# A change to a kernel

A Trainium2 kernel in Tile. Each change is traced through the code before it is run; then its result is given, and at the end why.

## The inputs

From the reference program:

~~~python
D_MODEL = 1024
BATCH = 1
SEQ = 256
DEPTH = 1
CHUNK = 64
Q_BLOCK = 128
ATT_HEADS = 8
ATT_HEAD_DIM = 64
ATT_WIDTH = ATT_HEADS * ATT_HEAD_DIM
IDX_HEADS = 8
IDX_DIM = 64
TOPK_MAX = 256
REL_BUCKETS = 32
REL_MAX_DIST = 1024
CONV_CH = 512
CONV_WIDTH = 31
N_BRANCH = 2
PEER_HEADS = 8
N_KEYS = 128
N_EXPERTS = N_KEYS * N_KEYS
PEER_QDIM = 256
PEER_HALF = PEER_QDIM // 2
PEER_TOPK = 16
PEER_TOKEN_BLOCK = 128
PLE_DIM = 256
EPS = 1e-6
IN_WIDTHS = (ATT_WIDTH, ATT_WIDTH, ATT_WIDTH, IDX_HEADS * IDX_DIM, IDX_DIM, IDX_HEADS, 2 * CONV_CH, N_BRANCH * D_MODEL)
IN_TOTAL = 3 * ATT_WIDTH + IDX_HEADS * IDX_DIM + IDX_DIM + IDX_HEADS + 2 * CONV_CH + N_BRANCH * D_MODEL
CTX_LEN = 256
GRID_W = 64
D_MIX = D_MODEL
D_CONV = D_MIX // 2
D_RWKV = D_MIX - D_CONV
RWKV_HEAD = 64
RWKV_HEADS = D_RWKV // RWKV_HEAD
W_LORA = 64
A_LORA = 64
G_LORA = 128
N_DIR = 2
D_FF = ((8 * D_MODEL // 3 + 127) // 128) * 128
PROJ = 3 * D_CONV + 3 * D_RWKV + W_LORA + A_LORA + G_LORA
def setup_inputs(seed=0):
    out = dict(first_inputs(seed))
    for name, value in second_inputs(seed + 1).items():
        if name != "x":
            out[name + "_2"] = value
    return out
def setup_inputs(seed=0):
    import zlib
    import numpy as np
    out = dict(_drawn_inputs(seed))
    spreads = {}
    factors = {'rel_bias': 3.026,
     'b_gate': 5.868,
     'q_norm_g': 3.935,
     'k_norm_g': 4.287,
     'conv_ln_b': 3.869,
     'ple_norm_g': 6.212,
     'ctx_2': 8.0,
     'c_ctx_2': 8.0,
     'ada_b_2': 4.541,
     'rw_w0_2': 3.631,
     'rw_w_up_2': 8.0,
     'rw_a0_2': 2.868,
     'rw_k_k_2': 24.172,
     'rw_k_a_2': 8.0,
     'rw_ln_g_2': 5.931,
     'rw_ln_b_2': 64.0,
     'ffn_conv_b_2': 40.77,
     'norm2_g_2': 3.113}
    for name, (base, spread) in spreads.items():
        noise = np.random.default_rng([zlib.crc32(name.encode()), seed]).standard_normal(out[name].shape)
        drawn = base * np.exp(spread * noise) if base else spread * noise
        out[name] = __import__('jax').numpy.asarray(drawn.astype(out[name].dtype))
    for name, factor in factors.items():
        out[name] = (out[name] * factor).astype(out[name].dtype)
    return out
~~~

## The kernel

This version passes the check below. Parts that the changes do not touch are left out, as marked.

~~~python
import math
from contextlib import ExitStack
from itertools import chain, cycle
import numpy as np
import concourse.bass as bass
import concourse.tile as tile
from concourse import mybir
from concourse._compat import with_exitstack
import concourse._compat as _compat
def _warn_once_fixed(msg, *args, **kwargs):
    pass
_compat.warn_once_per_call_stack = _warn_once_fixed
# ... lines 13 to 22 left out
OP = mybir.AluOpType
AX = mybir.AxisListType
PSUM = bass.MemoryType.PSUM
# ... lines 26 to 28 left out
H = 8
# ... lines 30 to 35 left out
CH = 64
HB = CH // 2
NCH = 128 // CH
NEG = -3.0e38
GONE = -3.3e38
_C = {}
_off = 0
for _n, _w in (("ident2", 64), ("chunk", NCH), ("nmb_0", 128), ("nmb_1", 128),
               ("nmx_0", 128), ("nmx_1", 128), ("mst_0", 128), ("mst_1", 128), ("min_0", 128), ("min_1", 128),
               ("ones", 1), ("iota", 50)):
    _C[_n] = (_off, _w)
    _off += _w
NCST = _off
# ... lines 49 to 64 left out
_off = 0
for _n, _w in (("ffn", D), ("final", D), ("gate", 2 * D),
               ("lng", 512)):
    _R[_n] = (_off, _w)
    _off += _w
NROW = _off
@with_exitstack
def block_kernel(ctx: ExitStack, tc: tile.TileContext, I, out):
    nc = tc.nc
    def pool(name, bufs=1, space=None, stack=ctx, side="left"):
        kw = {"reuse_waits": "tile", "side": side} if space is None else {"space": space}
        return stack.enter_context(tc.tile_pool(name=name, bufs=bufs, **kw))
    ps = pool("ps", space=PSUM)
    pers = pool("pers")
    cur = {}
    def use_stage(p, r=4, hi=0, every=0, tags=("wr",)):
        cur["w"] = (p, r, hi, every, tags)
        cur.setdefault("n", 0)
    sm = pool("sm")
    dr = pool("dr", space=DRAM)
    def bank(tag="mm", bufs=4, shape=(128, 512), name=None):
        return ps.tile(list(shape), F32, tag=tag, bufs=bufs, name=name or tag)
    def tp_bank():
        return bank("tp", 2)
    x = pers.tile([128, NT, D], F32, name="x")
    ident = pers.tile([128, 128], F32, name="ident")
    cst = pers.tile([128, NCST], F32, name="cst")
    vec = pers.tile([128, NVEC], F32, name="vec")
    nc.sync.dma_start(out=x[:, 0], in_=I["x"][:128, :])
    nc.sync.dma_start(out=ident, in_=I["ident"])
    nc.sync.dma_start(out=vec, in_=I["vec"])
    def C(n):
        o, w = _C[n]
        return cst[:, o:o + w]
# ... lines 99 to 104 stand in the diff
    sqrt0 = pers.tile([128, 1], F32, name="sqrt0")
    nc.scalar.activation(sqrt0, epsc[:, 0:1], AF.Sqrt)
    def row(p, n, tag=None, o=0, w=None, bufs=1, t=None):
        ro, rw = _R[n]
        w = w or rw
        if t is None:
            t = p.tile([128, w], F32, tag=tag or "row_" + n, name="row_" + n, bufs=bufs)
        src = I["rows"]
        nc.sync.dma_start(out=t, in_=bass.AP(tensor=src.tensor, offset=src.offset + ro + o, ap=[[0, 128], [1, w]]))
        return t
    rows4 = pers.tile([4, 512], F32, name="rows4")
    def spread(n):
        i = ROWS4.index(n)
        p = bank()
        nc.tensor.matmul(p, ident[:4, i:i + 1].to_broadcast([4, 128]), rows4, start=True, stop=True)
        return p
    def split(h, l, src):
        nc.scalar.activation(h, src, AF.Copy)
        nc.vector.tensor_tensor(l, src, h.bitcast(F32), op=OP.subtract)
    def stage(src, n=1024, to=None):
        wst, nr, nh, every, tags = cur["w"]
        cur["n"] += 1
        w = wst.tile([128, 1024], F32, tag=tags[cur["n"] % len(tags)], bufs=nr, name="wr") if to is None else to
        nc.sync.dma_start(out=w[:, :n], in_=src)
        if not nh:
            return w,
        wh, wl = [wst.tile([128, 1024], F32R, tag=i, bufs=nh, name=i) for i in ("wh", "wl")]
        nc.scalar.activation(wh[:, :n], w[:, :n], AF.Copy)
        e = nc.gpsimd if cur["n"] * every % 4 < every else nc.vector
        e.tensor_tensor(wl[:, :n], w[:, :n], wh[:, :n].bitcast(F32), op=OP.subtract)
        return wh, wl
    def parts(a, b):
        return [(a[0], b[0])] if len(a) == 1 else [(a[0], b[0]), (a[0], b[1]), (a[1], b[0])]
    def times(o, x_j, w_j, start, stop):
# ... lines 139 to 141 left out
    def lin2(X, nk, srcs, tiles, done, ncol=512, kper=2, tag="mm"):
        acc = {t: bank(tag, 4 if tag == "mm" else 2) for t in tiles}
        for s, src in enumerate(srcs):
            w = stage(src, kper * ncol)
            for j in range(kper):
                kc = s * kper + j
                w_j = [a[:, j * ncol:(j + 1) * ncol] for a in w]
                for i, t in enumerate(tiles):
                    x_j = [a[:, kc, i * 128:(i + 1) * 128] for a in X]
# ... lines 151 to 153 left out
    def lin1(X, src, T, o):
        w = stage(src)
        for kc in range(8):
            times(o, [a[:, kc * 128:(kc + 1) * 128] for a in w], [a[:, kc, :T] for a in X], kc == 0, kc == 7)
    def whole(p, tag, nk=8, T=256):
        return p.tile([128, nk, T], F32, tag=tag, name=tag),
    def hl(p, tag, nk=8, T=256):
        h = p.tile([128, nk, T], F32R, tag=tag + "h", name=tag + "h")
        l = p.tile([128, nk, T], F32R, tag=tag + "l", name=tag + "l")
        return h, l
    def transpose_into(X, src, c0, n=8, k0=0):
        for g in range(0, n, 4):
            m = min(4, n - g)
            p = tp_bank()
            for j in range(m):
                nc.tensor.transpose(p[:, j * 128:(j + 1) * 128], src[:, (g + j) * 128:(g + j + 1) * 128], ident)
            pv = p[:, :m * 128].rearrange("p (k t) -> p k t", k=m)
            nc.scalar.activation(X[0][:, k0 + g:k0 + g + m, c0:c0 + 128], pv, AF.Copy)
    def heads(a):
        return a.rearrange("p (h d) -> p h d", h=H)
    def v4(p):
        return p.rearrange("p (b t) -> p b t", b=4)
    def to_bank(src, n=4):
        p = tp_bank()
        for j in range(n):
            nc.tensor.transpose(p[:, j * 128:(j + 1) * 128], src(j), ident)
# ... lines 180 to 188 left out
    HALF = [slice(0, 512), slice(512, D)]
# ... lines 190 to 212 left out
    def diag_of(r):
        d = sm.tile([128, 128], F32, tag="diag", name="diag")
        nc.vector.tensor_scalar(d, ident, r, None, op0=OP.mult)
        return d
    def norm_T(src, g, X, c0=0, shift=None, diag=None, p_=None):
        for q in range(0, 8, 4):
            p = tp_bank()
            for j in range(4):
                b = src[:, (q + j) * 128:(q + j + 1) * 128]
                if diag is None:
                    nc.tensor.transpose(p[:, j * 128:(j + 1) * 128], b, ident)
                else:
                    nc.tensor.matmul(p[:, j * 128:(j + 1) * 128], b, diag, start=True, stop=True)
            o = [t[:, q:q + 4, c0:c0 + 128] for t in X]
            w = o[0] if len(o) == 1 else junk(p_).rearrange("p (k t) -> p k t", k=4) if p_ else None
            for k in range(4):
                pk, gk = p[:, k * 128:(k + 1) * 128], g[:, q + k:q + k + 1]
                if w is None:
                    end = nc.scalar.activation(o[0][:, k], pk, AF.Copy, scale=gk).ins
# ... lines 232 to 236 left out
                elif shift is None:
                    end = nc.scalar.activation(w[:, k], pk, AF.Copy, scale=gk).ins
                else:
                    end = nc.scalar.activation(w[:, k], pk, AF.Identity, scale=gk, bias=shift[:, k:k + 1]).ins
            if w is not None and len(o) == 2:
                if q:
                    end = nc.scalar.activation(o[0], w, AF.Copy).ins
# ... lines 244 to 247 left out
    def halves(p, tag="hn", bufs=2):
        return [p.tile([128, 512], F32, tag=tag, name=tag, bufs=bufs) for _ in range(2)]
    mod = dr.tile([48, 128], F32, name="mod")
    scv = pers.tile([128, 8, 2], F32, name="scv")
    mcol = pers.tile([128, 2, 6, 8], F32, name="mcol")
    def ada_out(p_, j, n, products, tag):
        p = bank(tag, 4 if tag == "mm" else 2)
# ... lines 255 to 260 left out
        if part in (2, 5):
            nc.tensor.transpose(p[:4, 128:256], mcol[:, 0, part, k0:k0 + 4], ident)
            mt = p_.tile([4, 128], F32, tag="adat", name="adat")
# ... lines 264 to 269 left out
    def ada(p_, j):
        w = []
        for kp in range(4):
            w.append(p_.tile([128, 2, 512], F32, tag="wada", bufs=WADA, name="wada"))
# ... lines 274 to 278 left out
        ada_out(p_, j, 2, products, "mm")
# ... lines 280 to 290 left out
    sv = pg.tile([128, NT, H, 2, TOPK], F32, name="sv")
    si = pg.tile([128, NT, H, 2, TOPK], F32, name="si")
# ... lines 293 to 301 left out
    def subkeys_one(t, sc):
        for c in range(2):
            p = bank()
# ... lines 305 to 308 left out
            nc.scalar.activation(qp, p[:, :128], AF.Copy)
            p = bank()
            last = nc.tensor.matmul(p[:, :128], qp, sk0[:, c], start=True, stop=True).ins
            end = nc.scalar.activation(sc[:, c * 128:(c + 1) * 128], p[:, :128], AF.Copy).ins
        return last, end
    def subkeys(h):
        qp = pa.tile([128, 2, 256], F32, tag="qp", name="qp", bufs=2)
        for c in range(2):
            p = bank()
            lin1(h2T, I["w_peer_q"][2 * h + c], 256, p[:, :256])
            nc.scalar.activation(qp[:, c], p[:, :256], AF.Copy)
# ... lines 320 to 322 left out
        for t in range(NT):
            p = bank()
# ... lines 325 to 327 left out
            nc.scalar.activation(sc[t], p[:, :256], AF.Copy)
        return sc
    def best(t, h, sc):
        for c in range(2):
            s = sc[:, c * 128:(c + 1) * 128]
            iu = sm.tile([128, TOPK], U32, tag="iu", name="iu", bufs=2)
            for r in range(2):
                v8 = sv[:, t, h, c, r * 8:(r + 1) * 8]
                nc.vector.max(out=v8, in_=s)
                nc.vector.max_index(out=iu[:, r * 8:(r + 1) * 8], in_max=v8, in_values=s)
                if r == 0:
                    nc.vector.match_replace(out=s, in_to_replace=v8, in_values=s, imm_value=GONE)
# ... lines 340 to 349 left out
    def pairs(t, h, eng):
        cs = pg.tile([128, NCAND], F32, tag="cs", name="cs", bufs=2)
        ci = pg.tile([128, NCAND], F32, tag="ci", name="ci", bufs=2)
        for dst, src in ((cs, sv), (ci, si)):
            a, b = src[:, t, h, 0], src[:, t, h, 1]
            for o, i, m, w in strips:
                eng.tensor_tensor(dst[:, o:o + m * w].rearrange("p (m w) -> p m w", m=m),
                                  a[:, i:i + m, None].to_broadcast([128, m, w]),
                                  b[:, None, :w].to_broadcast([128, m, w]), op=OP.add)
        return cs, ci
    def route(t, h, cs, ci, early=0):
# ... lines 361 to 363 left out
        for r in range(2):
            v8 = ts[:, r * 8:(r + 1) * 8]
            nc.vector.max(out=v8, in_=cs)
            nc.vector.max_index(out=tj[:, r * 8:(r + 1) * 8], in_max=v8, in_values=cs)
            if r == 0:
                nc.vector.match_replace(out=cs, in_to_replace=v8, in_values=cs, imm_value=GONE)
# ... lines 370 to 372 left out
        for e0, e1 in ((0, early), (early, TOPK)) if early else ((0, TOPK),):
            n = e1 - e0
            oh = pg.tile([128, TOPK, NCAND], F32, tag="oh", name="oh")[:, :n]
            nc.vector.tensor_tensor(oh, C("iota")[:, None, :].to_broadcast([128, n, NCAND]),
                                    tjf[:, e0:e1, None].to_broadcast([128, n, NCAND]), op=OP.is_equal)
            nc.vector.tensor_tensor(oh, oh, ci[:, None, :].to_broadcast([128, n, NCAND]), op=OP.mult)
            nc.vector.tensor_reduce(ef[:, e0:e1], oh, op=OP.add, axis=AX.X)
            done = nc.vector.tensor_copy(eidx[t, h][:, e0:e1], ef[:, e0:e1]).ins
        return ts, done
    def weigh(t, h, ts, _=None):
# ... lines 383 to 389 left out
    with ExitStack() as st:
# ... lines 391 to 401 left out
        def load_bias(t):
            S = 128 * (t + 1)
            b = p1.tile([128, H, S], F32, tag="bias", name="bias", bufs=1)
            a = brd[:, :]
            nc.sync.dma_start(out=b, in_=bass.AP(tensor=a.tensor, offset=a.offset + 128 - t * 128,
                                                 ap=[[1, 128], [512, H], [1, S]]))
# ... lines 408 to 421 left out
        def head_norm_T(dst, gcol):
            def done(t, p):
# ... lines 424 to 426 left out
                nc.vector.tensor_reduce(ss, sq.rearrange("p (h d) -> p h d", h=H), op=OP.add, axis=AX.X)
                r = rstd_of(sm, ss, 8, 1.0 / 64, epsc[:, 0:1], "rstd8")
                qn = p1.tile([128, 512], F32, tag="qn", name="qn", bufs=2)
                nc.vector.tensor_tensor(qn.rearrange("p (h d) -> p h d", h=H),
                                        p.rearrange("p (h d) -> p h d", h=H),
                                        r[:, :, None].to_broadcast([128, H, 64]), op=OP.mult)
                tr = tp_bank()
                for j in range(4):
                    nc.tensor.transpose(tr[:, j * 128:(j + 1) * 128], qn[:, j * 128:(j + 1) * 128], ident)
                nc.scalar.activation(dst[:, :, t * 128:(t + 1) * 128], tr.rearrange("p (k t) -> p k t", k=4),
                                     AF.Copy, scale=gcol)
            return done
        def qi_done(t, p):
            qn = p1.tile([128, 512], F32, tag="qn", name="qn", bufs=2)
            nc.scalar.activation(qn, p, AF.Copy)
            tr = tp_bank()
            for j in range(4):
                nc.tensor.transpose(tr[:, j * 128:(j + 1) * 128], qn[:, j * 128:(j + 1) * 128], ident)
            nc.vector.tensor_copy(qiT[:, :, t * 128:(t + 1) * 128], tr.rearrange("p (k t) -> p k t", k=4))
        def ki_done(t, p):
            ki = p1.tile([128, 128], F32, tag="ki", name="ki")
            nc.scalar.activation(ki, p[:, :128], AF.Copy)
            nc.vector.tensor_copy(wi[:, t], p[:, 128:136])
            tr = tp_bank()
            nc.tensor.transpose(tr[:, :128], ki, ident)
            nc.scalar.activation(kiT[:, t * 128:(t + 1) * 128], tr[:, :128], AF.Copy)
        W = I["w_att"]
        both = [0, 1]
# ... lines 455 to 457 left out
        def index(t):
            S = 128 * (t + 1)
            score = p1.tile([128, 256], F32, tag="score", name="score", bufs=1)
            for g in range(2):
                for s in range(2):
                    p = bank("ac", 2)
                    for b in range(2):
                        nc.tensor.matmul(p[:, b * S:(b + 1) * S],
                                         qiT[s * 64:(s + 1) * 64, 2 * g + b, t * 128:(t + 1) * 128],
                                         kiT[s * 64:(s + 1) * 64, :S], start=True, stop=True)
                    rl = p1.tile([128, 512], F32, tag="rl", name="rl", bufs=2)
                    nc.scalar.activation(rl[:, :2 * S], p[:, :2 * S], AF.Relu)
                    for b in range(2):
                        h = 2 * (2 * g + b) + s
                        r = rl[:, b * S:(b + 1) * S]
                        if h == 0:
                            nc.vector.tensor_scalar(score[:, :S], r, wi[:, t, 0:1], None, op0=OP.mult)
                        else:
                            nc.vector.scalar_tensor_tensor(score[:, :S], r, wi[:, t, h:h + 1], score[:, :S],
                                                           op0=OP.mult, op1=OP.add)
            nc.vector.scalar_tensor_tensor(score[:, :S], score[:, :S], idx_scale, vis[:, t, :S],
                                           op0=OP.mult, op1=OP.add)
            work = p1.tile([128, 256], F32, tag="work", name="work", bufs=1)
            m8 = sm.tile([128, 8], F32, tag="m8", name="m8", bufs=2)
            cur = score
            for _ in range(8):
                nc.vector.max(out=m8, in_=cur[:, :S])
                nc.vector.match_replace(out=work[:, :S], in_to_replace=m8, in_values=cur[:, :S], imm_value=GONE)
                cur = work
            negm = p1.tile([128, 256], F32, tag="negm", name="negm", bufs=2)
            nc.vector.tensor_tensor(negm[:, :S], work[:, :S], score[:, :S], op=OP.is_equal)
            nc.vector.tensor_scalar(negm[:, :S], negm[:, :S], -1.0e30, None, op0=OP.mult)
            NM[t] = negm
        def attention(t):
            S = 128 * (t + 1)
            load_bias(t)
            negm = NM[t]
            lg = p1.tile([128, H, S], F32, tag="lg", name="lg")
            for g in range(2):
                for s in range(2):
                    p = bank("ac", 2)
                    for b in range(2):
                        h = 2 * (2 * g + b) + s
                        o = p[:, b * S:(b + 1) * S]
                        nc.tensor.matmul(o, flip, bias[t][:, h], start=True, stop=False)
                        nc.tensor.matmul(o, qT[s * 64:(s + 1) * 64, 2 * g + b, t * 128:(t + 1) * 128],
                                         kT[s * 64:(s + 1) * 64, 2 * g + b, :S], start=False, stop=True)
                    nc.vector.tensor_tensor(lg[:, 4 * g + s:4 * g + s + 3:2, :],
                                            p[:, :2 * S].rearrange("p (s k) -> p s k", s=2),
                                            negm[:, None, :S].to_broadcast([128, 2, S]), op=OP.add)
            nmx = sm.tile([128, 8], F32, tag="nmx", name="nmx")
            nc.vector.tensor_reduce(nmx, lg, op=OP.max, axis=AX.X, negate=True)
            se = sm.tile([128, 8], F32, tag="se", name="se")
            for h in range(H):
                nc.scalar.activation(lg[:, h], lg[:, h], AF.Exp, bias=nmx[:, h:h + 1], accum_out=se[:, h:h + 1])
            nc.vector.reciprocal(se, se)
            po = bank("ac", 2)
            for h in range(H):
                tr = tp_bank()
                for j in range(t + 1):
                    nc.tensor.transpose(tr[:, j * 128:(j + 1) * 128], lg[:, h, j * 128:(j + 1) * 128], ident)
                pT = p1.tile([128, 256], F32, tag="pT", name="pT", bufs=2)
                nc.scalar.activation(pT[:, :S], tr[:, :S], AF.Copy)
                for j in range(t + 1):
                    nc.tensor.matmul(po[:, h * 64:(h + 1) * 64], pT[:, j * 128:(j + 1) * 128],
                                     vt[:, j, h * 64:(h + 1) * 64], start=j == 0, stop=j == t)
            ot = p1.tile([128, 512], F32, tag="qn", name="ot", bufs=2)
            nc.vector.tensor_tensor(ot.rearrange("p (h d) -> p h d", h=H), po.rearrange("p (h d) -> p h d", h=H),
                                    se[:, :, None].to_broadcast([128, H, 64]), op=OP.mult)
# ... lines 527 to 532 stand in the diff
        nc.sync.dma_start(out=vis, in_=I["vis"])
        flip = p1.tile([128, 128], F32, name="flip")
        nc.sync.dma_start(out=flip, in_=I["flip"])
        qg8 = p1.tile([128, 1], F32, name="qg8")
        nc.vector.tensor_scalar(qg8, V1("qg"), 0.125, None, op0=OP.mult)
        for t in range(NT):
            index(t)
        ohb = p1.tile([32, 512], F32, tag="sq", name="ohb", bufs=2)
        nc.sync.dma_start(out=ohb, in_=I["oh"])
        rb = p1.tile([32, 8], F32, name="rb")
        nc.sync.dma_start(out=rb, in_=I["rel_bias"])
        pb = bank()
        nc.tensor.matmul(pb[:8, :], rb, ohb, start=True, stop=True)
        brel = p1.tile([8, 512], F32, tag="qn", name="brel", bufs=2)
        nc.vector.tensor_copy(brel, pb[:8, :])
        brd = dr.tile([8, 512], F32, name="brd")
        nc.sync.dma_start(out=brd, in_=brel)
        u = p1.tile([128, 4, TAPS - 1 + 256], F32, tag="u", name="u")
        nc.vector.memset(u[:, :, :TAPS - 1], 0.0)
        for j in range(4):
            p = bank()
            lin1(hT, I["w_glu"][2 * j], 256, p[:, :256])
            lin1(hT, I["w_glu"][2 * j + 1], 256, p[:, 256:])
            sg = pA.tile([128, 256], F32, tag="sg", name="sg", bufs=2)
            nc.scalar.activation(sg, p[:, 256:], AF.Sigmoid)
            nc.vector.tensor_tensor(u[:, j, TAPS - 1:], p[:, :256], sg, op=OP.mult)
        lin2(hT, 8, [W[4 * 0 + s] for s in range(4)], both, head_norm_T(qT, qg8))
        lin2(hT, 8, [W[4 * 1 + s] for s in range(4)], both, head_norm_T(kT, V1("kg")))
        lin2(hT, 8, [W[4 * 2 + s] for s in range(4)], both,
             lambda t, p: nc.scalar.activation(vt[:, t], p, AF.Copy))
        for t in range(NT):
            attention(t)
        sc2 = scv.rearrange("p k s -> p (k s)")
        nc.scalar.activation(sc2, V("c"), AF.Sigmoid)
# ... lines 567 to 583 left out
        pm = bank()
        for j in range(4):
            nc.tensor.matmul(pm[:, :256], mean, yc[:, j], start=j == 0, stop=j == 3)
        nc.vector.tensor_tensor(yc, yc, pm[:, None, :256].to_broadcast([128, 4, 256]), op=OP.subtract)
        sqc = p1.tile([128, 4, 256], F32, tag="u", name="sqc")
        nc.scalar.activation(sqc, yc, AF.Square)
        pm = bank()
# ... lines 591 to 595 left out
        nc.vector.tensor_tensor(yc, yc, rc[:, None, :].to_broadcast([128, 4, 256]), op=OP.mult)
# ... lines 597 to 605 left out
        for n in range(2):
            sl = slice(n * 512, (n + 1) * 512)
# ... lines 608 to 626 left out
        def add_out(t, tag):
            for n in range(2):
                p = bank(tag, 4 if tag == "mm" else 2)
# ... lines 630 to 668 left out
    def experts(t, h, pacc):
        last = h == H - 1 and t == NT - 1
# ... lines 671 to 673 left out
        for g, width in groups:
# ... lines 675 to 690 left out
            for n in range(width):
                nc.scalar.activation(dg_[:, n:n + 1], dots[:, n:n + 1], AF.Copy,
# ... lines 693 to 695 left out
            if h == H - 1 and g == groups[-1 - last][0]:
# ... lines 697 to 699 left out
            for n in range(g, g + width):
# ... lines 701 to 703 left out
                if n in to_pe and not (h == H - 1 and n >= TOPK - 2):
                    dg = pg.tile([128, 128], F32, tag="dg", name="dg", bufs=2)
                    nc.scalar.activation(dg, ident, AF.Copy, scale=c)
                    for q in range(2):
                        nc.tensor.matmul(pacc[q], dg, v[:, q * 512:(q + 1) * 512],
                                         start=first and n == to_pe[0], stop=h == H - 1 and n == TOPK - 4)
                else:
                    for q in HALF if last and n == TOPK - 1 else [slice(0, D)]:
# ... lines 712 to 719 left out
    for t in range(NT):
# ... lines 721 to 723 left out
        pacc = [bank("ac", 2) for _ in range(2)]
        for h in range(H):
# ... lines 726 to 731 left out
            else:
                for g in range(h + 1 if h else 0, min(h + 2, H)):
                    with tc.issue_after(unit_end[H + g - LEAD]):
                        weigh(1, g, *route(1, g, *pairs(1, g, nc.gpsimd)))
            unit_end.append(experts(t, h, pacc))
            if t == 0:
                if h == 0:
                    sc01 = pe.tile([128, 256], F32, tag="sc0", name="sc01")
                    subkeys_one(1, sc01)
                    best(1, 0, sc01)
                if h == ADA:
                    for j in range(4):
                        ada(pa, j)
                for g in AHEAD.get(h, ()):
                    best(1, g, sc[g][1])
    sA.close()
    def ada_row(p_, j):
        acc = p_.tile([128, 512], F32, tag="acc", name="acc")
        yield
        for kp in range(4):
            w = p_.tile([128, 1024], F32, tag="wada", bufs=2, name="wada")
            nc.sync.dma_start(out=w, in_=I["ada"][4 * j + kp])
            for jj in range(2):
                kc = 2 * kp + jj
                wv, c = w[:, jj * 512:(jj + 1) * 512], scv[:, kc, 0:1]
                if kc == 0:
                    nc.scalar.activation(acc, wv, AF.Copy, scale=c)
                else:
                    nc.vector.scalar_tensor_tensor(acc, wv, c, acc, op0=OP.mult, op1=OP.add)
            yield
        def products(p, b):
            nc.tensor.matmul(p, acc[:, b * 128:(b + 1) * 128], C("ones"), start=True, stop=True)
        ada_out(p_, j, 1, products, "ac")
    def mrow(p, part, tag):
        t = p.tile([128, D], F32, tag=tag, name=tag)
# ... lines 767 to 777 stand in the diff
        wT = p_.tile([65, T], F32, tag="wT", name="wT")
        aT_ = p_.tile([65, T], F32, tag="aT", name="aT")
        nc.vector.memset(wT[64:65, :], 1.0)
        nc.vector.memset(aT_[64:65, :], 1.0)
        nc.scalar.activation(wT[:64, :], p[:64, :T], AF.Tanh)
        nc.scalar.activation(aT_[:64, :], p[64:, :T], AF.Copy)
        gT = None
        if need_g:
            p = bank()
            lin1(X, I["w_lora"][1], T, p[:, :T])
            gT = p_.tile([128, T], F32, tag="gT", name="gT")
            nc.scalar.activation(gT, p[:, :T], AF.Sigmoid)
        return wT, aT_, gT
    def norm_kk(p_, k, kk, sfx=""):
        sq = p_.tile([128, 512], F32, tag="e" + sfx, name="sq", bufs=2)
        nc.vector.tensor_tensor(kk, k, spread("kk"), op=OP.mult)
        nc.scalar.activation(sq, kk, AF.Square)
        ss = sm.tile([128, 8], F32, tag="ss8", name="ss8", bufs=2)
        nc.vector.tensor_reduce(ss, heads(sq), op=OP.add, axis=AX.X)
        nc.vector.tensor_scalar(ss, ss, 1e-24, None, op0=OP.max)
        r = sm.tile([128, 8], F32, tag="rstd8", name="rstd8", bufs=2)
        nc.scalar.activation(r, ss, AF.Sqrt)
        nc.vector.reciprocal(r, r)
        nc.vector.tensor_tensor(heads(kk), heads(kk), r[:, :, None].to_broadcast([128, H, 64]), op=OP.mult)
        return kk
    def scan_local(p_, d, wT, aT_, c0, k, v, kk, r, out, sfx=""):
        def t512(tag, bufs=1):
            return p_.tile([128, 512], F32, tag=tag + sfx, name=tag, bufs=bufs)
        def t4(tag, bufs=1):
            return t512(tag, bufs).rearrange("p (b t) -> p b t", b=4)
        up = []
        for i in range(2):
            u_ = t512("hat", 2)
            nc.sync.dma_start(out=u_[:65], in_=I["lora_up"][d, :, i])
            up.append(u_[:65])
        p = bank()
        nc.tensor.matmul(p, wT[:, c0:c0 + 128], up[0], start=True, stop=True)
        sg = t512("sg")
        nc.scalar.activation(sg, p, AF.Sigmoid)
        p = bank()
        nc.tensor.matmul(p, aT_[:, c0:c0 + 128], up[1], start=True, stop=True)
        a = t512("a")
        nc.scalar.activation(a, p, AF.Sigmoid)
        yield
        kd = t512("kd")
# ... lines 823 to 826 left out
        for b in range(4):
            nc.tensor.matmul(pw[:, b * NCH:(b + 1) * NCH], sg[:, b * 128:(b + 1) * 128], C("chunk"),
                             start=True, stop=True)
        wC = sm.tile([128, 4, NCH], F32, tag="wC", name="wC", bufs=2)
        nc.scalar.activation(wC.rearrange("p b c -> p (b c)"), pw[:, :4 * NCH], AF.Exp, scale=-DECAY)
        def cumul(mask):
            p = bank()
            nc.tensor.matmul(p, C(mask), sg, start=True, stop=True)
            return p
        def ex(p, sign):
            e = t512("e", 2)
            nc.scalar.activation(e, p, AF.Exp, scale=sign * DECAY)
            return e
        def featT(src, tag, eng):
            p = to_bank(lambda j: src[:, j * 128:(j + 1) * 128])
            o = t4(tag)
            if eng == 0:
                nc.scalar.activation(o, v4(p), AF.Copy)
            else:
                nc.vector.tensor_copy(o, v4(p))
            return o
        pI = cumul(f"min_{d}")
        e = ex(pI, 1)
        bh = t512("hat", 2)
        nc.vector.tensor_tensor(bh, a, e, op=OP.mult)
        bT = featT(bh, "bT", 1)
        kh = t512("hat", 2)
        nc.gpsimd.tensor_tensor(kh, kd, e, op=OP.mult)
        kT_ = featT(kh, "kT", 0)
        yield
        if r is not None:
            e = ex(pI, -1)
            rt = t512("hat", 2)
            nc.vector.tensor_tensor(rt, r, e, op=OP.mult)
            rT = featT(rt, "rT", 1)
            yield
        e = t512("e", 2)
        nc.vector.tensor_tensor(e, pI, sg, op=OP.subtract)
        nc.scalar.activation(e, e, AF.Exp, scale=-DECAY)
        R = p_.tile([128, 2, 512], F32, tag="R" + sfx, name="R")
        nc.vector.tensor_tensor(R[:, 0], kk, e, op=OP.mult)
        KT = featT(R[:, 0], "KT", 0)
        yield
        e = ex(cumul(f"mst_{1 - d}"), -1)
        kW, nbW = t512("kW"), t512("nbW")
        nc.gpsimd.tensor_tensor(kW, kd, e, op=OP.mult)
        nc.vector.scalar_tensor_tensor(nbW, a, -1.0, e, op0=OP.mult, op1=OP.mult)
        yield
        X = p_.tile([128, 2, 512], F32, tag="X" + sfx, name="X")
        RQ = y = None
        if r is not None:
            RQ = t4("RQ")
            y = t512("yl")
        cyc = {("q", 0): [("q", 5 if sfx else 4)], ("q", 1): [("e", 2), ("hat", 2), ("sg", 1), ("e", 2), ("hat", 2)],
               ("T", 0): [("T", 3)], ("T", 1): [("kd", 1), ("a", 1), ("KT", 1)]}
        def parity(par):
            o = par * 64
            cnt = {"q": 0, "T": 0}
            def tb(kind):
# ... lines 886 to 970 stand in the diff
        MN = []
        for c in range(NCH):
            MN.append(t4("q", 5 if sfx else 4))
            rs = slice(c * CH, (c + 1) * CH)
            dW = p_.tile([128, 4, 64], F32, tag="dW" + sfx, name="dW")
            nc.gpsimd.tensor_tensor(dW, C("ident2")[:, None, :].to_broadcast([128, 4, 64]),
                                    wC[:, :, c:c + 1].to_broadcast([128, 4, 64]), op=OP.mult)
            p = bank()
            for h in range(H):
                o, b = (h % 2) * 64, h // 2
                hs = slice(h * 64, (h + 1) * 64)
                nc.tensor.matmul(p[o:o + 64, b * 128:b * 128 + 64], X[rs, 0, hs], nbW[rs, hs],
                                 start=True, stop=True)
                q = p[o:o + 64, b * 128 + 64:(b + 1) * 128]
                nc.tensor.matmul(q, kW[rs, hs], v[rs, hs], start=True, stop=False)
                nc.tensor.matmul(q, nbW[rs, hs], X[rs, 1, hs], start=False, stop=True)
            nc.vector.tensor_tensor(MN[c][:, :, :64], v4(p)[:, :, :64], dW, op=OP.add)
            nc.scalar.activation(MN[c][:, :, 64:], v4(p)[:, :, 64:], AF.Copy)
            yield
        out += [MN, RQ, y]
    def together(*gens):
        gens = list(gens)
        while gens:
            for g in list(gens):
                if next(g, gens) is gens:
                    gens.remove(g)
            yield
    def run(*gens):
        for _ in together(*gens):
            pass
    def scan(*args, **kw):
        o = []
        run(scan_local(*args, o, **kw))
        return o
    def scan_state(p_, d, P, MN, RQ=None, y=None, out=None, tag="tp"):
        order = range(NCH) if d == 0 else range(NCH - 1, -1, -1)
        py = [bank(tag, 4 if tag == "mm" else 2) for _ in range(2)] if RQ is not None else None
        for c in order:
            if RQ is not None:
                for h in range(H):
                    o, b = (h % 2) * 64, h // 2
                    nc.tensor.matmul(py[h % 2][c * CH:(c + 1) * CH, b * 64:(b + 1) * 64],
                                     RQ[o:o + 64, b, c * CH:(c + 1) * CH], P[o:o + 64, b], start=True, stop=True)
            Pn = p_.tile([128, 4, 64], F32, tag=f"P{d}", name="P", bufs=2)
            if P is None:
                nc.gpsimd.tensor_copy(Pn, MN[c][:, :, 64:])
            else:
                p = bank()
                for h in range(H):
# ... lines 1020 to 1025 left out
            yield
        if RQ is not None:
# ... lines 1028 to 1039 left out
    with ExitStack() as st:
# ... lines 1041 to 1049 left out
        wT, aT_, _ = lora(pr, hcT, 256, False)
        for j, o in ((4, kc_), (5, vc_)):
            lin2(hcT, 8, [W2[4 * j + s] for s in range(4)], both,
                 lambda t, p, o=o: nc.scalar.activation(o[:, t], p, AF.Copy))
    with ExitStack() as st:
# ... lines 1055 to 1057 left out
        for d in range(2):
            P = None
            for t in ((0, 1), (1, 0))[d]:
                MN, _, _ = scan(px, d, wT, aT_, t * 128, kc_[:, t], vc_[:, t], kk_[t], None)
# ... lines 1062 to 1070 left out
    MN_d = [dtile(f"MN{c}", (128, 512)) for c in range(NCH)]
# ... lines 1072 to 1077 left out
    def front(t, pq, then):
        es = [pr.tile([128, 512], F32, tag=n, name="ple_e") for n in ("e", "cc")]
        if t == 0:
# ... lines 1081 to 1083 left out
            def ple(n):
                def done(t_, p):
                    e = es[n] if t_ == 0 else pr.tile([128, 512], F32, tag="s", name="ple_e")
                    nc.scalar.activation(e, p, AF.Copy)
# ... lines 1088 to 1095 left out
        X = whole(pq, "X", T=128)
        with tc.issue_after(norm_T(x[:, t], V("ple"), X)):
# ... lines 1098 to 1100 left out
        for n in range(2):
# ... lines 1102 to 1111 left out
            lin2(X, 8, [I["w_ple_gate"][4 * n + s] for s in range(4)], [t], done)
# ... lines 1113 to 1115 left out
        X = whole(pr, "Xh", T=128)
# ... lines 1117 to 1119 left out
        norm_end[t] = norm_T(x[:, t], g_x, X, 0, s_x, diag, pq)
        wT, aT_, gT = lora(pr, X, 128, True)
        gup = pr.tile([128, 512], F32, tag="s", name="gup")
        nc.sync.dma_start(out=gup, in_=I["g_up"])
        p = bank()
        nc.tensor.matmul(p, gT, gup, start=True, stop=True)
        gg = pr.tile([128, 512], F32, tag="e", name="gg")
        nc.scalar.activation(gg, p, AF.Copy)
# ... lines 1128 to 1131 left out
        def proj(j, done):
            lin2(X, 8, [W2[4 * j + s] for s in range(4)], [t], done)
        def cp(o):
            return lambda t_, p: nc.scalar.activation(o, p, AF.Copy)
# ... lines 1136 to 1140 left out
        proj(4, cp(k))
        proj(5, cp(v))
        proj(3, cp(r))
        def rest():
            cc = pr.tile([128, 512], F32, tag="cc", name="cc")
            u_ = pr.tile([128, 512], F32, tag="e", name="u_")
            proj(1, cp(cc))
            yield
            proj(2, lambda t_, p: nc.vector.tensor_tensor(u_, p, cc, op=OP.mult))
            yield
            featT_out(u_, U_d[t])
            yield
            cbs = pr.tile([128, 512], F32, tag="cc", name="cbs")
            proj(0, cp(cbs))
            yield
            featT_out(cbs, CB_d[t])
            yield
# ... lines 1158 to 1161 left out
            nc.vector.tensor_reduce(s8, heads(bo), op=OP.add, axis=AX.X)
            b2 = pr.tile([128, 512], F32, tag="s", name="b2")
            nc.vector.tensor_tensor(heads(b2), heads(v), s8[:, :, None].to_broadcast([128, H, 64]), op=OP.mult)
            nc.vector.tensor_tensor(b2, b2, spread("lnb"), op=OP.add)
            nc.sync.dma_start(out=BO_d[t], in_=b2)
            yield
# ... lines 1168 to 1174 left out
    def scans0(rest, kk, k, v, r, wT, aT_):
        n = 0
        def go(g):
            nonlocal n
            for _ in g:
# ... lines 1180 to 1182 left out
        with ExitStack() as st:
            pq = pool("ps0", stack=st)
            norm_kk(pq, k, kk)
            for d in range(2):
                o, P = [], []
                go(scan_local(pq, d, wT, aT_, 0, k, v, kk, r, o))
                MN, RQ, y = o
                if d == 1:
                    for c in range(NCH):
                        nc.sync.dma_start(out=MN_d[c], in_=flat(MN[c]))
                    nc.sync.dma_start(out=RQ_d, in_=flat(RQ))
                else:
                    go(scan_state(pq, d, state[d], MN, RQ, y, out=P))
# ... lines 1196 to 1198 left out
    class Early:
        names = ("e", "hat", "sg", "a", "kd", "bT", "kT", "rT", "KT", "R")
        tags = tuple(n + d for n in names for d in "01")
        def __init__(self, early):
            self.early, self.late = early, None
            for d in "10":
                for n in self.names:
                    w = 1024 if n == "R" else 512
                    early.tile([128, w], F32, tag=n + d, name=n, bufs=2 if n in ("e", "hat") else 1)
        def tile(self, *args, **kw):
            return (self.early if kw["tag"] in self.tags else self.late).tile(*args, **kw)
    def backward(pq, kk, k, v, r, wT, aT_, ys):
        o, P = [], []
        yield from scan_local(pq, 1, wT, aT_, 0, k, v, kk, r, o, sfx="1")
        yield from scan_state(pq, 1, state[1], *o, out=P)
        nc.gpsimd.tensor_copy(ys[1], o[2])
        B = back
        yield from scan_state(pq, 1, P[0], [v4(b_) for b_ in B[:NCH]], v4(B[NCH]), ys[0])
    def forward(pq, kk, k, v, r, wT, aT_, ys):
        o = []
        yield from scan_local(pq, 0, wT, aT_, 0, k, v, kk, r, o, sfx="0")
        yield from scan_state(pq, 0, state[0], *o, tag="mm")
# ... lines 1221 to 1237 left out
    two = Early(pool("ps1", stack=st))
    norm_kk(two, k, kk, "1")
    scans = [f(two, kk, k, *feats, ys) for f in (backward, forward)]
    for _ in range(4):
# ... lines 1242 to 1251 left out
    for b_, src in zip(back, MN_d + [RQ_d]):
# ... lines 1253 to 1262 left out
    two.late = pool("ps2", stack=sR, side="right")
    fill = chain(*[ada_row(px, j) for j in range(4, 12)])
    for _ in range(BACK):
        next(scans[0])
    steps = 0
    while next(scans[1]) != "solved":
        next(scans[0], None)
        with tc.issue_after(norm_end[1]):
            for _ in range(FILL):
# ... lines 1272 to 1310 left out
    def group_norm(t):
        y = yy[:, t * 512:(t + 1) * 512]
        s8 = sm.tile([128, 8], F32, tag="ss8", name="s8", bufs=2)
        nc.vector.tensor_reduce(s8, heads(y), op=OP.add, axis=AX.X)
        nc.vector.tensor_scalar(s8, s8, 1.0 / 64, None, op0=OP.mult)
        nc.vector.tensor_tensor(heads(y), heads(y), s8[:, :, None].to_broadcast([128, H, 64]), op=OP.subtract)
# ... lines 1317 to 1319 left out
        nc.vector.tensor_reduce(s8, heads(sq), op=OP.add, axis=AX.X)
        r8 = rstd_of(sm, s8, 8, 1.0 / 64, epsc[:, 1:2], "rstd8")
        nc.vector.tensor_tensor(heads(y), heads(y), r8[:, :, None].to_broadcast([128, H, 64]), op=OP.mult)
# ... lines 1323 to 1327 left out
    po = {(t, n): bank("ac", 2) if t == 0 else bank() for t in range(NT) for n in range(2)}
# ... lines 1329 to 1350 left out
    pd = {(t, n): (bank("ac", 2) if n == 0 else bank("tp", 2)) for t in range(NT) for n in range(2)}
    fw = V("fw").rearrange("p (j k) -> p j k", j=NFF)
    fb = V("fb")
    def up(j):
        p = bank()
# ... lines 1356 to 1380 left out
    def down(jobs):
        ws = []
        for i, (j, *_) in enumerate(jobs):
            use_stage(pw if i < 3 else w5, 3, 3, every=3)
            ws.append(stage(I["ffn_down"][j]))
        for t in range(NT):
            for (j, *aa), w in zip(jobs, ws):
# ... lines 1388 to 1416 left out
def _cols(v):
    return np.ascontiguousarray(v.reshape(-1, 128).T)
def _constants():
    f = np.float32
    c = np.zeros((128, NCST), f)
    def put(n, a):
        o, w = _C[n]
        c[:, o:o + w] = a
    i = np.arange(128)
    put("ident2", (i[:, None] % 64) == np.arange(64)[None, :])
    s, t = i[:, None], i[None, :]
    same = (s // CH) == (t // CH)
    lo, up = [s <= t, s >= t], [s < t, s > t]
    put("chunk", (i[:, None] // CH) == np.arange(NCH)[None, :])
    half = (s // HB) == (t // HB)
    for d in range(2):
        put(f"nmb_{d}", -1.0 * (half & up[d]))
        put(f"nmx_{d}", -1.0 * (same & ~half & up[d]))
        put(f"mst_{d}", 1.0 * (same & up[d]))
        put(f"min_{d}", 1.0 * (same & lo[d]))
# ... lines 1437 to 1448 left out
def host_arrays(inp):
# ... lines 1450 to 1452 left out
    A["ident"] = np.eye(128, dtype=f)
    A["cst"], A["oh"], A["vis"], A["flip"] = _constants()
# ... lines 1455 to 1475 left out
    put("cw", g["conv_w"][0][:, 0, :].T.reshape(4, 128, TAPS).transpose(1, 0, 2))
# ... lines 1477 to 1479 left out
    put("sw", g["conv_a_w_2"][0].T.reshape(4, 128, 3).transpose(1, 0, 2))
    put("fw", g["ffn_conv_w_2"][0].reshape(9, -1).T.reshape(NFF, 128, 9).transpose(1, 0, 2))
# ... lines 1482 to 1498 left out
    A["pT"] = g["p"][0, 0].T.reshape(2, 128, 256).transpose(1, 0, 2)
# ... lines 1500 to 1513 left out
def kernel(**inputs):
# ... lines 1515 to 1518 left out
    for name, a in host_arrays(inputs).items():
        arrays["in_" + name] = a
        args[name] = nc.dram_tensor("in_" + name, a.shape, mybir.dt.from_np(a.dtype), kind="ExternalInput").ap()
    out = nc.dram_tensor("out_0", (256, D), F32, kind="ExternalOutput").ap()
# ... lines 1523 to 1526 left out
~~~

## The check

Each version is built for the chip and then run in the instruction-level simulator with its race detector on. The run must end, and the outputs must be finite and agree with the reference within bounds. A version can fail by a data race, a semaphore race, a deadlock, NaN or inf, wrong values, a read of memory that it has not written, or a refusal by the build. The simulator fills memory that was never written with NaN and refuses most reads of bytes that still belong to an earlier tile. Tile gives a tile its slot at its first write; tiles of one tag take their slots in the order in which the code first writes them, while other ready work may be reordered; a deadlock over slots is found when the kernel is built.

## Change 1, to the kernel above

~~~diff
--- before.py
+++ after.py
@@ -99,6 +99,13 @@
     def V(n):
         o, w = _V[n]
         return vec[:, o:o + w]
+    cmask = pers.tile([128, 8, CH], F32, name="cmask")
+    def chunk_masks():
+        o, _ = _C["nmb_0"]
+        a = cst[:, o:o + 1024].rearrange("p (m t) -> p m t", m=8)
+        for c in range(NCH):
+            r = slice(c * CH, (c + 1) * CH)
+            nc.gpsimd.tensor_copy(cmask[r], a[r, :, r])
     epsc = pers.tile([128, 2], F32, name="epsc")
     nc.vector.memset(epsc[:, 0:1], EPS)
     nc.vector.memset(epsc[:, 1:2], GN_EPS)
@@ -527,6 +534,7 @@
             transpose_into(aT, ot, t * 128, n=4)
         lin2(hT, 8, [W[4 * 3 + s] for s in range(4)], both, qi_done)
         nc.sync.dma_start(out=cst, in_=I["cst"])
+        chunk_masks()
         nc.sync.dma_start(out=rows4, in_=I["rows4"])
         lin2(hT, 8, [I["w_kw"][s] for s in range(2)], both, ki_done, ncol=136, kper=4)
         vis = p1.tile([128, NT, 256], F32, name="vis")
@@ -767,11 +775,23 @@
         a = mod[:, :]
         nc.sync.dma_start(out=t, in_=bass.AP(tensor=a.tensor, offset=a.offset + part * D, ap=[[0, 128], [1, D]]))
         return t
-    def mm4(lhs, rhs):
+    ROWS = [slice(c * CH, (c + 1) * CH) for c in range(NCH)]
+    def mm8(lhs, rhs, w=CH):
         p = bank()
         for b in range(4):
-            nc.tensor.matmul(p[:, b * 128:(b + 1) * 128], lhs(b), rhs(b), start=True, stop=True)
+            l, r = lhs(b), rhs(b)
+            for c in ROWS:
+                nc.tensor.matmul(p[c, b * w:(b + 1) * w], l[c], r[c], start=True, stop=True)
         return p
+    def mm8f(lhs, rhs):
+        p = bank()
+        for b in range(4):
+            l, r = lhs(b), rhs(b)
+            for c in ROWS:
+                nc.tensor.matmul(p[c, b * CH:(b + 1) * CH], l[:, c], r[:, c], start=True, stop=True)
+        return p
+    def v8(p):
+        return p[:, :4 * CH].rearrange("p (b t) -> p b t", b=4)
     def lora(p_, X, T, need_g):
         p = bank()
         lin1(X, I["w_lora"][0], T, p[:, :T])
@@ -886,85 +906,95 @@
                 l = cyc[kind, par]
                 tag, bufs = l[cnt[kind] % len(l)]
                 cnt[kind] += 1
-                return t4(tag, bufs)
+                return t512(tag, bufs)
+            def tc8(kind):
+                return v8(tb(kind))
+            def small(tag):
+                return p_.tile([128, 4, CH], F32, tag=f"{tag}{par}{sfx}", name=tag)
             def f(T_):
                 return lambda b: T_[o:o + 64, b, :]
             def blk(T_):
                 return lambda b: T_[:, b]
             def hd(b):
                 return slice((2 * b + par) * 64, (2 * b + par + 1) * 64)
-            def msk(n):
-                return C(n)[:, None, :].to_broadcast([128, 4, 128])
-            def masked(o_, p, n, neg=False):
+            def msk(n, d_):
+                i = 2 * ("nmb", "nmx", "mst", "min").index(n) + d_
+                return cmask[:, i:i + 1].to_broadcast([128, 4, CH])
+            def masked(o_, p, n, d_, neg=False):
                 if neg:
-                    nc.vector.scalar_tensor_tensor(o_, v4(p), -1.0, msk(n), op0=OP.mult, op1=OP.mult)
+                    nc.vector.scalar_tensor_tensor(o_, v8(p), -1.0, msk(n, d_), op0=OP.mult, op1=OP.mult)
                 else:
-                    nc.vector.tensor_tensor(o_, v4(p), msk(n), op=OP.mult)
+                    nc.vector.tensor_tensor(o_, v8(p), msk(n, d_), op=OP.mult)
                 return o_
             def cp(p):
-                o_ = tb("q")
+                o_ = tc8("q")
+                nc.scalar.activation(o_, v8(p), AF.Copy)
+                return o_
+            def cpw(p):
+                o_ = v4(tb("q"))
                 nc.scalar.activation(o_, v4(p), AF.Copy)
                 return o_
-            Eb = masked(tb("q"), mm4(f(KT), f(bT)), f"nmb_{1 - d}")
-            p = mm4(f(bT), f(KT))
-            ET = masked(tb("T"), p, f"nmb_{d}")
-            yield
-            E2 = cp(mm4(blk(ET), blk(Eb)))
-            E2T = cp(mm4(blk(Eb), blk(ET)))
-            T1 = tb("T")
-            nc.gpsimd.tensor_tensor(T1, ET, ident[:, None, :].to_broadcast([128, 4, 128]), op=OP.add)
-            LT = masked(t4(f"LT{par}"), p, f"nmx_{d}")
-            yield
-            E4 = cp(mm4(blk(E2T), blk(E2)))
-            E4T = cp(mm4(blk(E2), blk(E2T)))
-            yield
-            AkT = masked(t4(f"AkT{par}"), mm4(f(kT_), f(KT)), f"mst_{d}")
-            p = mm4(blk(E2), blk(T1))
-            T2 = tb("T")
-            nc.vector.tensor_tensor(T2, v4(p), T1, op=OP.add)
-            E8 = cp(mm4(blk(E4T), blk(E4)))
-            yield
-            p = bank()
-            for b in range(4):
-                nc.tensor.matmul(p[:, b * 64:(b + 1) * 64], AkT[:, b], v[:, hd(b)], start=True, stop=True)
-            nc.scalar.activation(heads(R[:, 1])[:, par:H:2], p[:, :256].rearrange("p (b d) -> p b d", b=4), AF.Copy)
+            Eb = masked(tc8("q"), mm8f(f(KT), f(bT)), "nmb", 1 - d)
+            p = mm8f(f(bT), f(KT))
+            ET = masked(tc8("T"), p, "nmb", d)
+            yield
+            E2 = cp(mm8(blk(ET), blk(Eb)))
+            E2T = cp(mm8(blk(Eb), blk(ET)))
+            T1 = tc8("T")
+            nc.gpsimd.tensor_tensor(T1, ET, C("ident2")[:, None, :].to_broadcast([128, 4, CH]), op=OP.add)
+            LT = masked(small("LT"), p, "nmx", d)
+            yield
+            E4 = cp(mm8(blk(E2T), blk(E2)))
+            E4T = cp(mm8(blk(E2), blk(E2T)))
+            yield
+            AkT = masked(small("AkT"), mm8f(f(kT_), f(KT)), "mst", d)
+            p = mm8(blk(E2), blk(T1))
+            T2 = tc8("T")
+            nc.vector.tensor_tensor(T2, v8(p), T1, op=OP.add)
+            E8 = cp(mm8(blk(E4T), blk(E4)))
+            yield
+            p = mm8(blk(AkT), lambda b: v[:, hd(b)])
+            nc.scalar.activation(heads(R[:, 1])[:, par:H:2], v8(p), AF.Copy)
             for Ek in (E4, E8):
                 T1 = T2
-                p = mm4(blk(Ek), blk(T1))
-                T2 = tb("T")
-                nc.vector.tensor_tensor(T2, v4(p), T1, op=OP.add)
+                p = mm8(blk(Ek), blk(T1))
+                T2 = tc8("T")
+                nc.vector.tensor_tensor(T2, v8(p), T1, op=OP.add)
                 yield
             T1 = T2
-            w = cp(mm4(blk(E8), blk(T1)))
-            yield
-            p = mm4(blk(E8), blk(w))
-            T2 = tb("T")
-            nc.vector.tensor_tensor(T2, v4(p), T1, op=OP.add)
-            yield
-            U1 = cp(mm4(blk(T2), lambda b: R[:, :, hd(b)]))
-            yield
-            Z = cp(mm4(blk(LT), blk(U1)))
+            w = cp(mm8(blk(E8), blk(T1)))
+            yield
+            p = mm8(blk(E8), blk(w))
+            T2 = tc8("T")
+            nc.vector.tensor_tensor(T2, v8(p), T1, op=OP.add)
+            yield
+            U1 = cpw(mm8(blk(T2), lambda b: R[:, :, hd(b)], 128))
+            yield
+            Z = cpw(mm8(blk(LT), blk(U1), 128))
             yield
             if r is not None:
-                arb = masked(t4(f"LT{par}"), mm4(f(bT), f(rT)), f"min_{d}", neg=True)
-                ark = masked(t4(f"AkT{par}"), mm4(f(kT_), f(rT)), f"min_{d}")
-            p = mm4(blk(T2), blk(Z))
+                arb = masked(small("LT"), mm8f(f(bT), f(rT)), "min", d, neg=True)
+                ark = masked(small("AkT"), mm8f(f(kT_), f(rT)), "min", d)
+            p = mm8(blk(T2), blk(Z), 128)
             for i in range(2):
                 nc.vector.tensor_tensor(heads(X[:, i])[:, par:H:2], v4(p)[:, :, i * 64:(i + 1) * 64],
                                         U1[:, :, i * 64:(i + 1) * 64], op=OP.add)
             yield
             if r is not None:
+                ps_ = [bank() for _ in ROWS]
+                for b in range(4):
+                    for p, c in zip(ps_, ROWS):
+                        nc.tensor.matmul(p[o:o + 64, b * CH:(b + 1) * CH], X[c, 0, hd(b)], arb[c, b],
+                                         start=True, stop=True)
+                for p, c in zip(ps_, ROWS):
+                    nc.vector.tensor_tensor(RQ[o:o + 64, :, c], v8(p)[o:o + 64], rT[o:o + 64, :, c], op=OP.add)
                 p = bank()
                 for b in range(4):
-                    nc.tensor.matmul(p[o:o + 64, b * 128:(b + 1) * 128], X[:, 0, hd(b)], arb[:, b],
-                                     start=True, stop=True)
-                nc.vector.tensor_tensor(RQ[o:o + 64], v4(p)[o:o + 64], rT[o:o + 64], op=OP.add)
-                p = bank()
-                for b in range(4):
-                    q = p[:, b * 64:(b + 1) * 64]
-                    nc.tensor.matmul(q, ark[:, b], v[:, hd(b)], start=True, stop=False)
-                    nc.tensor.matmul(q, arb[:, b], X[:, 1, hd(b)], start=False, stop=True)
-                nc.scalar.activation(heads(y)[:, par:H:2], p[:, :256].rearrange("p (b d) -> p b d", b=4), AF.Copy)
+                    for c in ROWS:
+                        nc.tensor.matmul(p[c, b * 64:(b + 1) * 64], ark[c, b], v[c, hd(b)], start=True, stop=False)
+                    for c in ROWS:
+                        nc.tensor.matmul(p[c, b * 64:(b + 1) * 64], arb[c, b], X[c, 1, hd(b)], start=False, stop=True)
+                nc.scalar.activation(heads(y)[:, par:H:2], v8(p), AF.Copy)
                 yield
         yield from together(parity(0), parity(1))
         yield "solved"
~~~

### Trace

1. Hunks in order.
- Hunk 1: new `cmask` [128, 8, 64] fp32 in `pers` (2 KiB per partition); `chunk_masks()` copies diagonal blocks of `cst` into it on GpSimd.
- Hunk 2: `chunk_masks()` is called right after the DMA into `cst`.
- Hunk 3: `mm4` gives way to `mm8` (operand rows sliced by chunk), `mm8f` (operand columns sliced by chunk) and `v8` (first 256 columns as 4×64); banks of tag "mm", bufs 4.
- Hunk 4: `parity` uses compact [128, 4, 64] tiles; LT/AkT tags shrink; `cpw` is added; RQ uses two banks `ps_`; the y matmuls are reordered into two loops over `ROWS`.

2. `cmask` contents. Offsets: ident2 0, chunk 64, nmb_0 66, then eight masks of 128 ending at 1090, followed by ones and iota, so `o:o + 1024` is in bounds. The order nmb_0, nmb_1, nmx_0, …, min_1 gives index 2·k+d, which `msk` computes. c=0 copies partitions 0–63, columns 0–63; c=1 copies partitions 64–127, columns 64–127. Input and output share partitions, both in SBUF, legal for GpSimd. The copies follow the `cst` DMA in program order and write disjoint partitions. All of `cmask` is written before the first scan.

3. Compact layout. Every old 128×128 block is block-diagonal over chunks of 64, since each mask contains `same` or `half`. `mm8f` computes `l[:, c].T @ r[:, c]`, the diagonal block, into `p[c, b*64:(b+1)*64]`. `mm8` with `l[c]` [64, 64] and `r[c]` [64, w] gives block c of the product, which is exact when lhs is block-diagonal; rhs (`v`, `R[:, :, hd(b)]`, `U1`, `Z`) is indexed by token rows, so `r[c]` selects the right ones. The identity becomes `ident2`, where `(i % 64) == t`, the compact identity. With w=128 all 512 columns of both halves are written, and `cpw` reads them through `v4`. With w=64 only columns 0–255 are written, and `v8` reads only those.

4. Row tiles within one bank. The Trainium skill, "PSUM — Partial Sum Buffer", states that TensorE writes from different row tiles of one tiling mode collide in one bank × quadrant, while different quadrants of a bank are independent. In `mm8`, c=0 is row tile 0 into quadrants 0–1 and c=1 is row tile 64 into quadrants 2–3: never a shared quadrant. In `mm8f` all eight matmuls read partitions `o:o + 64`, one row tile. For RQ, row tiles c=0 and c=1 both write `p[o:o + 64]`, and `ps_` gives each its own bank. A bank handed from one parity to the other is reused only after its reader finishes. Whether the race detector counts per bank rather than per quadrant, the Trainium skill does not say; the printed MN loop writes both halves of one bank from one row tile only, so it gives no evidence either way.

5. Accumulation for y. Trip b=0: start on `p[0:64, 0:64]` clears bits in quadrants 0–1, start on `p[64:128, 0:64]` clears quadrants 2–3 only, then both `start=False` matmuls find their bits set and add. Trip b=1 clears the bits of b=0's finished columns, whose data stay. b=3 ends at column 256. Sums are right.

6. RQ values. `X[c, 0, hd(b)]` [64, 64] against `arb[c, b]` [64, 64] gives features × tokens of chunk c, written to `RQ[o:o + 64, :, c]`; both c and both parities cover RQ. The one SBUF input `rT` starts at partition o, as the output does.

7. "mm" slots, 4, first written in code order. Single scan, segment by segment (parity 0, then parity 1):
- S1: A0, B0, A1, B1. B0 and B1 are held until `LT = masked(small("LT"), p, ...)` in S2; A0 and A1 free after Eb.
- S2: two banks per parity pass through the two free slots, then LT frees B.
- S10 with r: arb, ark, p; the first two are freed by `masked` before p's reader.
- S11: `ps_` takes two banks plus p, three of four; the `ps_` readers need only X, arb and rT, all written earlier.
The new peak of two banks written before a read has two readers free of later banks. With backward and forward interleaved, four B banks held at once would leave none. The holds of B are unchanged by the diff, the number of yields is unchanged, and the stagger `BACK` is left out. At S11 one scan needs two slots while the other holds at most two B banks, or two `py` banks in forward's `scan_state(tag="mm")`, which starts only after forward's own S11. Two slots remain, which suffices: `ps_` frees, then p is granted. `ada_row` uses "ac".

8. Backward `scan_state` with `tag="tp"` allocates one "mm" bank at a time and reads it within the segment, so it adds no held bank at forward's S11.

9. SBUF tags. `tc8` and `cpw` call `tb` in the same sequence as before: q gets Eb, E2, E2T, E4, E4T, E8, w, U1, Z; T gets ET, T1, T2 four times. Lifetimes are unchanged, tiles are still [128, 512]. `small` builds `LT0`+sfx, the same names as `t4(f"LT{par}")` with the suffix; with sfx "0", "LT00" is not in `Early.tags`, so it goes to `late` as before. Partly written tiles are read only in columns 0–255, which are the written ones, so no stale bytes are read. `U1[:, :, i*64:(i+1)*64]` is a fully written `v4` view.

10. Space. `pers` grows by 2048 bytes for the whole kernel; scan pools shrink by 1024 bytes for each of four tags per scan. In the attention and expert phases the growth is not offset. The pool sizes there are partly left out, so the total cannot be formed.

11. Removed names. `mm4` had callers only in `parity` among the printed lines; lines elsewhere are left out. The new `v8` function is shadowed by locals in `best` and `route`, which assign before use. `c` in `mm8` is a slice, and the MN loop rebinds its own `c`.

12. Weighing. No step yields a certain fault. The riskiest new access is the alternation of row tiles 0 and 64 into one bank in `mm8`; the output slice `p[c, ...]` closes it by keeping each row tile on its own quadrants, and `ps_ = [bank() for _ in ROWS]` closes the one case where quadrants would coincide. Residual risks are a per-bank conflict report, the extra 2 KiB in an early phase, and slots in the interleaved scans. The forecast is a pass.

Verdict before the run: it passes the check (chance of passing: 72 in 100).

### Result

The version passed the check. It also gave the right result on a Trainium2 chip.

## Why change 1 passed

A near version failed with a data race:

~~~text
PsumBankConflict: PSUM bank conflict (core 0): PE WRITE(mm_9000) and the earlier PE WRITE(mm_9000) both use PSUM bank 4, partitions 0-31, and nothing orders them: the earlier instruction is PE instruction #2897 and engine PE is only synchronized with PE instructions through #2870. PSUM collision: two Tensor Engine matmuls from different row tiles (stationary operands at SBUF partitions 0 and 64, tiling mode 64x64) write the same PSUM bank quadrant (partitions 0-63 and 0-63) without ordering. The PE array runs different row tiles of one tiling mode concurrently; on trn2 this is NRT error 1004 (PSUM_COLLISION) at 4 or more fp32 columns per matmul and silently wrong sums at 1-2 columns.
[cut]
~~~

From that version to this one:

~~~diff
--- before.py
+++ after.py
@@ -982,10 +982,11 @@
             yield
             if r is not None:
-                p = bank()
+                ps_ = [bank() for _ in ROWS]
                 for b in range(4):
-                    for c in ROWS:
-                        nc.tensor.matmul(p[o:o + 64, b * 128 + c.start:b * 128 + c.stop], X[c, 0, hd(b)], arb[c, b],
+                    for p, c in zip(ps_, ROWS):
+                        nc.tensor.matmul(p[o:o + 64, b * CH:(b + 1) * CH], X[c, 0, hd(b)], arb[c, b],
                                          start=True, stop=True)
-                nc.vector.tensor_tensor(RQ[o:o + 64], v4(p)[o:o + 64], rT[o:o + 64], op=OP.add)
+                for p, c in zip(ps_, ROWS):
+                    nc.vector.tensor_tensor(RQ[o:o + 64, :, c], v8(p)[o:o + 64], rT[o:o + 64, :, c], op=OP.add)
                 p = bank()
                 for b in range(4):
~~~

The change splits each 128-row matmul of `parity` into two 64-row ones, so stationary operands now start at SBUF partitions 0 and 64: two row tiles. The deciding rule is in the Trainium skill, "PSUM — Partial Sum Buffer": TensorE writes from different row tiles of one tiling mode must not meet in one bank × quadrant. The message states the same, adding that such row tiles run concurrently.

`mm8` and the y loops write `p[c, ...]`, so row tile 0 owns partitions 0-63 and row tile 64 owns 64-127. `mm8f` reads `o:o + 64` for all eight matmuls, one row tile.

RQ is the exposed place: the operand is `X[c, 0, hd(b)]`, but the output partitions `o:o + 64` follow the parity, not c. The near version wrote both chunks into one `p = bank()`, at columns `b * 128 + c.start`. For parity 0 both hit partitions 0-63, which matches the message: operands at partitions 0 and 64, outputs "0-63 and 0-63". Disjoint columns did not help. With 64 columns per matmul, the message gives error 1004 on trn2 (not run).

`ps_ = [bank() for _ in ROWS]` gives each row tile its own bank, both live until the two `RQ[o:o + 64, :, c]` adds. The old code used one 128-row operand, `X[:, 0, hd(b)]`.

The trace in hindsight. Step 4 decided it: it listed row tile and quadrant for `mm8` and RQ, and the one row tile for `mm8f`, and named `ps_` as the closing line; step 12 repeated that the output slice and `ps_` close it. Three steps hold false details that do not touch the verdict. Step 7 miscounts the segments: by the yields of `parity`, `arb`, `ark` and `p` fall in segment 11 and `ps_` in segment 12, not 10 and 11, and step 8 repeats the wrong number. Step 3 calls every old 128×128 block block-diagonal, but the blocks of `U1` and `Z` are tokens by features and are not; the claim holds for the square token-by-token blocks.

The pass settles step 4's doubt: different row tiles on different quadrants of one bank raised no conflict, and the near message counts by bank quadrant. It also settles the 2048 extra bytes of step 10, the slot count of step 7 and the `mm4` callers of step 11. Steps 7, 10 and 11 rested on left-out lines: the stagger `BACK`, the pool sizes and unprinted callers.

To carry over. When a change slices a matmul's stationary operand by partitions, list for each matmul into a PSUM bank the operand's start partition and the output's quadrants. Two row tiles of one tiling mode that write the same quadrants need separate banks or an ordering, even at disjoint columns.
